# A change to a kernel

A Trainium2 kernel in Tile. Each change is traced through the code before it is run; then its result is given, and at the end why.

## The inputs

From the reference program:

~~~python
D_MODEL = 1024
BATCH = 1
SEQ = 128
DEPTH = 2
DEC_BATCH = 1
DEC_SEQ = 512
PAST_LEN = 128
GRID_W = 64
N_EVEN = (DEPTH + 1) // 2
N_ODD = DEPTH // 2
N_MOD = 9
D_FF = 2816
EPS = 1e-6
CONV_CH = D_MODEL // 2
CONV_W = 31
HG_HEADS = 4
HG_KDIM = 128
HG_VDIM = 128
HG_WIDTH = HG_HEADS * HG_KDIM
HG_CHUNK = 64
EVEN_IN = 2 * CONV_CH + 5 * HG_WIDTH
EVEN_MIX = CONV_CH + HG_HEADS * HG_VDIM
N_HEADS = 16
N_KV_HEADS = 4
HEAD_DIM = 64
GROUP = N_HEADS // N_KV_HEADS
WINDOW = 128
BLOCK = 128
ODD_IN = (N_HEADS + 2 * N_KV_HEADS) * HEAD_DIM
ROPE_AX = HEAD_DIM // 2
ROPE_BASE = 10000.0
kernel_name = 'hybrid_diffusion_conv_hgrn2_swa_step'
F32 = jnp.float32
_drawn_inputs = setup_inputs
def setup_inputs(seed: int = 0) -> dict:
    key = jax.random.key(seed)
    ks = jax.random.split(key, 26)
    nrm = lambda k, shape, s: jax.random.normal(k, shape, F32) * s
    return {
        'x_prompt': nrm(ks[0], (BATCH, SEQ, D_MODEL), 1.0),
        'x_sample': nrm(ks[1], (DEC_BATCH, DEC_SEQ, D_MODEL), 1.0),
        'c': nrm(ks[2], (DEC_BATCH, D_MODEL), 1.0),
        'state_hgrn': nrm(ks[3], (DEC_BATCH, N_EVEN, 2, HG_HEADS, HG_KDIM, HG_VDIM), 0.5),
        'cache_k': nrm(ks[4], (DEC_BATCH, N_ODD, PAST_LEN, N_KV_HEADS, HEAD_DIM), 1.0),
        'cache_v': nrm(ks[5], (DEC_BATCH, N_ODD, PAST_LEN, N_KV_HEADS, HEAD_DIM), 1.0),
        'c_ctx': nrm(ks[6], (D_MODEL,), 1.0),
        'w_mod': nrm(ks[7], (DEPTH, D_MODEL, N_MOD * D_MODEL), 0.5 * D_MODEL ** -0.5),
        'b_mod': nrm(ks[8], (DEPTH, N_MOD * D_MODEL), 0.02),
        'norm_g': 1.0 + nrm(ks[9], (DEPTH, 3, D_MODEL), 0.05),
        'ffn_w_in': nrm(ks[10], (DEPTH, 2, D_MODEL, 2 * D_FF), D_MODEL ** -0.5),
        'ffn_w_out': nrm(ks[11], (DEPTH, 2, D_FF, D_MODEL), D_FF ** -0.5),
        'ev_w_in': nrm(ks[12], (N_EVEN, D_MODEL, EVEN_IN), D_MODEL ** -0.5),
        'ev_w_out': nrm(ks[13], (N_EVEN, EVEN_MIX, D_MODEL), EVEN_MIX ** -0.5),
        'conv_w': nrm(ks[14], (N_EVEN, CONV_W, CONV_CH), CONV_W ** -0.5),
        'conv_b': nrm(ks[15], (N_EVEN, CONV_CH), 0.02),
        'conv_ln_g': 1.0 + nrm(ks[16], (N_EVEN, CONV_CH), 0.05),
        'conv_ln_b': nrm(ks[17], (N_EVEN, CONV_CH), 0.02),
        'hg_lb_raw': nrm(ks[18], (2, DEPTH + 1, HG_WIDTH), 0.5),
        'hg_norm_g': 1.0 + nrm(ks[19], (N_EVEN, HG_VDIM), 0.05),
        'od_w_in': nrm(ks[20], (N_ODD, D_MODEL, ODD_IN), D_MODEL ** -0.5),
        'od_w_out': nrm(ks[21], (N_ODD, N_HEADS * HEAD_DIM, D_MODEL), (N_HEADS * HEAD_DIM) ** -0.5),
        'q_norm_g': 1.0 + nrm(ks[22], (N_ODD, HEAD_DIM), 0.05),
        'k_norm_g': 1.0 + nrm(ks[23], (N_ODD, HEAD_DIM), 0.05),
        'sinks': nrm(ks[24], (N_ODD, N_HEADS), 0.5),
    }
def setup_inputs(seed=0):
    import zlib
    import numpy as np
    out = dict(_drawn_inputs(seed))
    spreads = {}
    factors = {'state_hgrn': 8.0,
     'cache_k': 4.079,
     'cache_v': 3.157,
     'conv_b': 8.0,
     'conv_ln_g': 6.819,
     'conv_ln_b': 8.0,
     'hg_norm_g': 7.774,
     'q_norm_g': 8.0,
     'sinks': 64.0}
    for name, (base, spread) in spreads.items():
        noise = np.random.default_rng([zlib.crc32(name.encode()), seed]).standard_normal(out[name].shape)
        drawn = base * np.exp(spread * noise) if base else spread * noise
        out[name] = __import__('jax').numpy.asarray(drawn.astype(out[name].dtype))
    for name, factor in factors.items():
        out[name] = (out[name] * factor).astype(out[name].dtype)
    return out
~~~

## The kernel

This version passes the check below. Parts that the changes do not touch are left out, as marked.

~~~python
import collections
from contextlib import ExitStack
import concourse.bass as bass
import concourse.tile as tile
from concourse import mybir
from concourse._compat import with_exitstack
F32 = mybir.dt.float32
F32R = mybir.dt.float32r
I32 = mybir.dt.int32
U8 = mybir.dt.uint8
AF = mybir.ActivationFunctionType
ALU = mybir.AluOpType
AX = mybir.AxisListType
P = 128
D = 1024
KD = D // P
TP, TS = 128, 512
T = TP + TS
# ... lines 19 to 25 stand in the diff
CONV_W = 31
N_PAIRS, N_SLOTS, N_WIDE = 16, 18, 6
WIDE = T + 45
AHEAD = 400
# ... lines 30 to 36 stand in the diff
ODD_START = (1, 1, 0, 0)
LAG, GROUPS = 1, (1, 2, 1)
STEP, NORM_STEP = 2800, 3500
SPLIT_AHEAD = 100
EPS = 1e-6
EVEN_ORDER = "b0 a0 a1 q0 s0 c1 g0 q1 d0 s1 c2 g1 c3 n0 q2 d1 s2 v1 g2 q3 d2 s3 g3 x0 e0 m06 d3 m68".split()
NEG = -1.0e30
R_COND, R_BMOD, R_NG, R_CB, R_CG, R_CLB, R_LB, R_HG, R_QK, R_CW = 0, 16, 160, 208, 212, 216, 220, 244, 245, 247
N_ROWS = 371
def segments(c0, n):
    out = []
    if c0 < TP:
        out.append((c0, min(TP, c0 + n) - c0, 0))
    s = max(c0, TP)
# ... lines 51 to 56 stand in the diff
class Trunk:
    def __init__(self, ctx, tc, i, o):
        self.tc, self.nc, self.i, self.o = tc, tc.nc, i, o
# ... lines 60 to 67 stand in the diff
        self.held = {}
        self.tmp = pool("tmp", 3)
        self.small = pool("small", 2)
        self.psum = ctx.enter_context(tc.tile_pool(name="psum", bufs=1, space=bass.MemoryType.PSUM))
        self.fillers, self.points = [], []
# ... lines 73 to 78 stand in the diff
        j = self.free_pairs.pop(0)
        self.held[name] = ("pair", j)
        return self.slots.tile([P, 2, T], dtype, tag=f"pair{j}", name=name)
    def two(self, name, dtype):
        if self.free_pairs:
            t = self.pair(name, dtype)
            return t[:, 0], t[:, 1]
        self.held[name] = ("two", None)
        return self.slot(f"{name}hi", dtype), self.slot(f"{name}lo", dtype)
    def slot(self, name, dtype=F32, n=T):
        assert name not in self.held, name
        if n > T:
            j = next(j for j in self.free_slots if j < N_WIDE)
            self.free_slots.remove(j)
            self.held[name] = ("slot", j)
            return self.slots.tile([P, WIDE], dtype, tag=f"slot{j}", name=name)[:, :n]
        never = float("inf")
        halves = [x for x in self.halves if x[2] == dtype]
        age = {"half": self.freed["half", halves[0][0], halves[0][1]] if halves else never,
               "slot": self.freed["slot", self.free_slots[0]] if self.free_slots else never,
               "pair": self.freed["pair", self.free_pairs[0]] if self.free_pairs else never}
        order = ("slot", "half", "pair")
        if self.spread_out:
            order = sorted(order, key=age.get) if dtype == F32 else ("slot", "half", "pair")
            if dtype == F32 and len(self.free_slots) <= KEPT:
                order = sorted(("half", "pair"), key=age.get) + ["slot"]
        kind = next(k for k in order if age[k] < never)
        if kind == "slot":
            j = next((j for j in self.free_slots if j >= N_WIDE and not self.spread_out), self.free_slots[0])
            self.free_slots.remove(j)
            self.held[name] = ("slot", j)
            return self.slots.tile([P, WIDE if j < N_WIDE else T], dtype, tag=f"slot{j}", name=name)[:, :n]
        if kind == "half":
            half = halves[0]
            self.halves.remove(half)
        else:
            j = self.free_pairs.pop(0)
            t = self.slots.tile([P, 2, T], dtype, tag=f"pair{j}", name=name)
            half = (j, 0, dtype, t)
            self.halves.append((j, 1, dtype, t))
            self.freed["half", j, 1] = self.freed["pair", j]
        self.held[name] = ("half", half)
        return half[3][:, half[1], :n]
    def free(self, *names):
        for name in names:
            kind, j = self.held.pop(name)
            if kind == "two":
                self.free(f"{name}hi", f"{name}lo")
                continue
            if kind == "all":
                self.free(*j)
                continue
            self.clock += 1
            if kind == "half":
                self.halves.append(j)
                self.freed["half", j[0], j[1]] = self.clock
                kind, j = "pair", j[0]
                both = [x for x in self.halves if x[0] == j]
                if len(both) < 2:
                    continue
                self.halves = [x for x in self.halves if x[0] != j]
            self.freed[kind, j] = self.clock
            (self.free_slots if kind == "slot" else self.free_pairs).append(j)
    def banks(self, n_mm, n_acc=0, n_mod=0):
        n_aux = 8 - n_mm - n_acc - n_mod
        self.bank, b = {}, 0
        for kind, n in (("mod", n_mod), ("mm", n_mm), ("acc", n_acc), ("aux", n_aux)):
            self.bank[kind] = list(range(b, b + n))
            b += n
    def ps(self, kind, name):
        ring = self.bank[kind]
        ring.append(ring.pop(0))
        return self.psum.tile([P, 512], F32, tag=f"bank{ring[-1]}", name=name)
    def mm(self, name):
        return self.ps("mm", name)
    def aux(self, name):
        return self.ps("aux", name)
    def fill(self, n=1):
# ... lines 157 to 165 stand in the diff
    def constants(self):
        nc, c, i = self.nc, self.const, self.i
        self.ident = c.tile([P, P], F32, name="ident")
        nc.sync.dma_start(out=self.ident, in_=i["ident"])
        self.one = c.tile([P, 1], F32, name="one")
        nc.gpsimd.memset(self.one, 1.0)
        self.zero = c.tile([P, 1], F32, name="zero")
        nc.gpsimd.memset(self.zero, 0.0)
        self.eps = c.tile([P, 1], F32, name="eps")
        nc.gpsimd.memset(self.eps, EPS)
        self.eps5 = c.tile([P, 1], F32, name="eps5")
        nc.gpsimd.memset(self.eps5, 1e-5)
        self.ones_d = c.tile([P, 1], F32, name="ones_d")
        nc.gpsimd.memset(self.ones_d, 1.0 / D)
# ... lines 180 to 190 left out
        self.modv = [c.tile([P, 9, KD, 2], F32, name=f"modv{l}") for l in range(2)]
        self.modA = c.tile([P, 6, KD, 2], F32, name="modA")
# ... lines 193 to 198 left out
        ps = self.aux(f"vps{b}")
        nc.tensor.transpose(ps[:, 0:n], vr[0:n, :], self.ident[0:n, 0:n])
        nc.scalar.copy(out=self.vecs[:, b * P:b * P + n], in_=ps[:, 0:n])
        self.free(f"vr{b}")
    def load_x(self):
        nc, i = self.nc, self.i
        self.xt = self.xp.tile([P, KD, T], F32, name="x")
        self.X = [self.xt[:, k, :] for k in range(KD)]
        rows = []
        for b in range(NB):
            src = i["x_prompt"][0] if b == 0 else i["x_sample"][0, (b - 1) * P:b * P, :]
# ... lines 210 to 216 left out
    def transpose_x(self, rows):
        nc = self.nc
        sums = self.small.tile([P, 16], F32, tag="rs", name="xsum", bufs=4)
        for b in range(NB):
            for h in range(2):
                sq = self.tmp.tile([P, 512], F32, tag="tmp", name="xsq")
                nc.scalar.activation(out=sq, in_=rows[b][h], func=AF.Square,
                                     accum_out=sums[:, h * NB + b:h * NB + b + 1])
                ps = self.mm(f"xps{b}_{h}")
                for j in range(4):
                    nc.tensor.transpose(ps[:, j * P:(j + 1) * P], rows[b][h][:, j * P:(j + 1) * P], self.ident)
                nc.vector.tensor_copy(self.xt[:, h * 4:h * 4 + 4, b * P:(b + 1) * P],
                                      ps.rearrange("p (j t) -> p j t", t=P))
                self.free(f"xr{b}_{h}")
        r = self.small.tile([P, 16], F32, tag="rs", name="r_x", bufs=4)
        r = r[:, 0:NB]
        nc.vector.tensor_tensor(out=r, in0=sums[:, 0:NB], in1=sums[:, NB:2 * NB], op=ALU.add)
# ... lines 234 to 243 stand in the diff
        self.cond32 = self.slot("cond32", n=KD * 32).rearrange("p (k c) -> p k c", c=32)
        nc.gpsimd.memset(self.cond32, 0.0)
        nc.gpsimd.memset(self.pick, 0.0)
        nc.gpsimd.memset(self.pick[:, 1:2], 1.0)
        for c in range(2):
            for out in (self.cond32, self.cond):
                nc.scalar.activation(out=out[:, :, c], in_=self.vecs[:, R_COND + c * KD:R_COND + (c + 1) * KD],
                                     func=AF.Silu)
    def mod_piece(self, l, slot, q):
        nc = self.nc
        ps = self.aux(f"mps{l}_{slot}_{q}")
        for kh in range(2):
            raw = self.load_w(self.i["w_mod"][l, kh * 512:(kh + 1) * 512, slot * D + q * 256:slot * D + (q + 1) * 256],
                              f"wm{l}_{slot}_{q}_{kh}")
            for j in range(4):
                nc.tensor.matmul(ps[32 * j:32 * j + 32, 0:256], lhsT=self.cond32[:, kh * 4 + j, :], rhs=raw[:, j, :],
                                 start=(kh == 0), stop=(kh == 1), tile_position=(0, 32 * j), skip_group_check=True)
        sb = self.tmp.tile([P, 512], F32, tag="tmp", name=f"msb{l}_{slot}_{q}")[:, 0:256]
        nc.scalar.copy(out=sb, in_=ps[:, 0:256])
        for t in range(2):
            nc.tensor.transpose(ps[:, 256 + t * P:256 + (t + 1) * P], sb[:, t * P:(t + 1) * P], self.ident)
        ks = slice(2 * q, 2 * q + 2)
        nc.vector.tensor_reduce(out=self.modv[l][:, slot, ks, :],
                                in_=ps[:, 256:512].rearrange("p (t j c) -> p t c j", j=4, c=32)[:, :, 0:2, :],
                                axis=AX.X, op=ALU.add)
        self.mod_use(l, slot, ks)
    def mod_step(self, l, slot, k):
# ... lines 271 to 274 left out
        for c in range(2):
            for j in range(2):
                acc, part = self.mod_acc[l, slot][c][j], w[:, 0, j * 512:(j + 1) * 512]
                col = self.cond[:, k, c:c + 1]
# ... lines 279 to 282 left out
    def mod_sum(self, l, slot):
        nc = self.nc
        ps = self.ps("mod", f"mps{l}_{slot}")
        acc = self.mod_acc.pop((l, slot))
# ... lines 287 to 292 left out
        sb = self.tmp.tile([P, 512], F32, tag="tmp", name=f"msb{l}_{slot}")[:, 0:256]
        nc.scalar.copy(out=sb, in_=ps[:, 0:256])
        for t in range(2):
            nc.tensor.transpose(ps[:, 256 + t * P:256 + (t + 1) * P], sb[:, t * P:(t + 1) * P], self.ident)
        src = ps[:, 256:512].rearrange("p (t j c) -> p j t c", j=4, c=32)[:, :, :, 0:2]
        nc.vector.tensor_copy(self.modv[l][:, slot].rearrange("p (j t) c -> p j t c", t=2), src)
        self.mod_use(l, slot, slice(0, KD))
    def mod_use(self, l, slot, ks):
        nc = self.nc
        m = self.modv[l][:, slot, ks, :]
        nk = ks.stop - ks.start
        wide = lambda r: (self.vecs[:, r + ks.start:r + ks.stop].rearrange("p (k o) -> p k o", o=1)
                          .to_broadcast([P, nk, 2]))
        nc.vector.tensor_tensor(out=m, in0=m, in1=wide(R_BMOD + l * 72 + slot * KD), op=ALU.add)
        i, kind = divmod(slot, 3)
        n = l * 3 + i
        if kind == 1:
            nc.vector.scalar_tensor_tensor(out=self.modA[:, n, ks], in0=m, scalar=1.0, in1=wide(R_NG + n * KD),
                                           op0=ALU.add, op1=ALU.mult)
        if kind == 2:
            nc.vector.tensor_scalar(out=self.modG[:, n, ks], in0=m, scalar1=(1.0 if i == 1 else 0.5), scalar2=None,
# ... lines 314 to 322 stand in the diff
            nc.scalar.activation(out=self.acc[:, c0:c0 + n], in_=self.X[0][:, c0:c0 + n], func=AF.Square)
            return
        if k >= KD - self.apart:
            if c == 0:
                self.accs.append(self.slot(f"apart{k}"))
            a = self.accs[k - KD + self.apart]
            nc.scalar.activation(out=a[:, c0:c0 + n], in_=self.X[k][:, c0:c0 + n], func=AF.Square)
            return
        sq = self.tmp.tile([P, 512], F32, tag="tmp", name="sq")
        nc.scalar.activation(out=sq[:, 0:n], in_=self.X[k][:, c0:c0 + n], func=AF.Square)
        nc.gpsimd.tensor_tensor(out=self.acc[:, c0:c0 + n], in0=self.acc[:, c0:c0 + n], in1=sq[:, 0:n], op=ALU.add)
    def rstd(self, sq_tiles, blocks, scale_col, eps, name, eng=None):
        nc = self.nc
        ps = self.aux(f"rs_{name}")
        m = len(blocks)
        for j, t0 in enumerate(blocks):
            for a, (s, s0) in enumerate(sq_tiles):
                nc.tensor.matmul(ps[:, j:j + 1], lhsT=s[:, t0 - s0:t0 - s0 + P], rhs=scale_col,
                                 start=(a == 0), stop=(a == len(sq_tiles) - 1), skip_group_check=True)
        r = self.small.tile([P, 16], F32, tag="rs", name=f"r_{name}", bufs=4)
        if eng:
            nc.scalar.activation(out=r[:, 0:m], in_=ps[:, 0:m], func=AF.Identity, bias=eps)
            self.inv_root(r[:, 0:m], r[:, 0:m], 1.0, name, eng)
        else:
            nc.scalar.activation(out=r[:, 0:m], in_=ps[:, 0:m], func=AF.Sqrt, bias=eps)
            nc.vector.reciprocal(out=r[:, 0:m], in_=r[:, 0:m])
        return r
    def inv_root(self, r, x, scale, name, eng=None):
# ... lines 351 to 354 left out
        tt = lambda out, a, b: eng.tensor_tensor(out=out, in0=a, in1=b, op=ALU.mult)
        nc.vector.tensor_scalar(out=y.bitcast(I32), in0=x.bitcast(I32), scalar1=-0.5, scalar2=float(0x5F1FFFF9),
                                op0=ALU.mult, op1=ALU.add)
        def add_times(out, a, c, b):
            if eng is nc.vector:
                eng.scalar_tensor_tensor(out=out, in0=a, scalar=c, in1=b, op0=ALU.add, op1=ALU.mult)
            else:
                eng.tensor_scalar(out=a, in0=a, scalar1=c, scalar2=None, op0=ALU.add)
# ... lines 363 to 365 left out
        eng.tensor_scalar(out=t, in0=t, scalar1=-0.703952253, scalar2=0.703952253 * 2.38924456,
                          op0=ALU.mult, op1=ALU.add)
        tt(y, t, y)
        tt(t, y, y)
        tt(t, t, x)
# ... lines 371 to 385 stand in the diff
    def norm_apply(self, n, c, pb, ks):
        nc = self.nc
        c0, w = CHUNKS[c]
        shift = self.modv[n // 3][:, 3 * (n % 3)]
        for k in ks:
            if c == 0:
                self.hhi[k], self.hlo[k] = self.two(f"h{k}", F32R)
            t = self.tmp.tile([P, 512], F32, tag="tmp", name="nt")
            for s0, sn, g in segments(c0, w):
                a = slice(s0 - c0, s0 - c0 + sn)
                b = slice(s0, s0 + sn)
                nc.vector.scalar_tensor_tensor(out=t[:, a], in0=self.X[k][:, b], scalar=self.modA[:, n, k, g:g + 1],
                                               in1=pb[:, a], op0=ALU.mult, op1=ALU.mult)
                nc.scalar.activation(out=self.hhi[k][:, b], in_=t[:, a], func=AF.Identity,
                                     bias=shift[:, k, g:g + 1])
# ... lines 401 to 407 stand in the diff
        nk, w = ap.shape[0] // P, ap.shape[1]
        with self.tc.high_priority(offset=AHEAD):
            raw = self.rawp.tile([P, KD * P], F32, tag="raw", name=f"raw_{name}")[:, 0:nk * w]
            raw = raw.rearrange("p (k m) -> p k m", m=w)
            self.nc.sync.dma_start(out=raw, in_=ap.rearrange("(k p) m -> p k m", p=P))
        return raw
    def split_w(self, raw, name):
# ... lines 415 to 421 stand in the diff
    def split_w_slots(self, raw, name):
        nk = raw.shape[1]
        view = lambda a: a.rearrange("p (k m) -> p k m", m=P)
        parts, names = ([], []), []
        with self.tc.high_priority(offset=AHEAD):
            def slot():
                names.append(f"{name}_{len(names)}")
                return view(self.slot(names[-1], F32R))
            a = min(nk, 5)
# ... lines 431 to 434 left out
            rest = nk - a
# ... lines 436 to 444 left out
        self.held[name] = ("all", names)
        return parts
    def split_x(self, src, hi, lo):
        nc = self.nc
        nc.scalar.copy(out=hi, in_=src)
        nc.vector.tensor_tensor(out=lo, in0=src, in1=hi.bitcast(F32), op=ALU.subtract)
    def product(self, *args):
        run(self.product_steps(*args))
    def product_steps(self, ps, w, x, c0, n):
        nc = self.nc
        (whi, wlo), (xhi, xlo) = w, x
        nk = len(xhi)
        for k in range(nk):
            terms = ((whi, xhi), (whi, xlo), (wlo, xhi))
            for j, (a, b) in enumerate(terms):
                self.last_mm = nc.tensor.matmul(ps, lhsT=a[k], rhs=b[k][:, c0:c0 + n],
                                                start=(k == 0 and j == 0), stop=(k == nk - 1 and j == 2))
            yield
    def ffn_first(self, l, which, j):
        w = self.i["ffn_w_in"][l, which]
        return [(w[:, o + j * P:o + (j + 1) * P], f"w{nm}{l}{which}_{j}") for nm, o in (("g", 0), ("u", DFF))]
    def prefetch(self):
        for ap, name in self.upcoming:
            self.ready[name] = self.split_w_slots(self.load_w(ap, name), name)
        self.upcoming = []
    def weights(self, ap, name):
        return self.ready.get(name) or self.split_w(self.load_w(ap, name), name)
# ... lines 472 to 518 stand in the diff
                xs = self.X[m][:, s0:s0 + sn]
                nc.vector.scalar_tensor_tensor(out=xs, in0=ps[:, s0 - c0:s0 - c0 + sn],
# ... lines 521 to 527 stand in the diff
                self.tick()
        if final:
            self.apart = APART[len(xhi)]
        tail, slotted = TAILS[len(xhi)] if final and not last else (0, 0)
        if tail:
            self.prefetch()
        for m in range(KD - tail):
            wt = weights(m)
            for c in range(2):
                yield from tile_chunk(m, c, wt)
            if final and last:
                self.store_y(m)
            self.point()
        if tail:
            ms = range(KD - tail, KD)
            wts = [weights(m, j < slotted) for j, m in enumerate(ms)]
            if tail < KD:
                self.root_table(self.X[KD - tail - 1][:, 0:1])
            for m, wt in zip(ms, wts):
                yield from tile_chunk(m, 0, wt)
            pb = self.norm_stats(n + 1, 0)
# ... lines 549 to 560 stand in the diff
    def store_y(self, m):
        nc, o = self.nc, self.o
        if m > 1:
            self.free(f"y{m - 2}")
        y = self.slot(f"y{m}")
        for c, (c0, n) in enumerate(CHUNKS):
            ps = self.aux(f"yp{m}_{c}")
            for t in range(c0, c0 + n, P):
                nc.tensor.transpose(ps[:, t - c0:t - c0 + P], self.X[m][:, t:t + P], self.ident)
            if c == 0:
                nc.scalar.copy(out=y[:, c0:c0 + n], in_=ps[:, 0:n])
# ... lines 572 to 578 left out
        for t0, n in CHUNKS:
# ... lines 580 to 587 left out
    def project_tokens(self, w_ap, dst, name):
        nc = self.nc
        ws = [self.split_w(self.load_w(w_ap[kh * 512:(kh + 1) * 512, :], f"{name}{kh}"), f"{name}{kh}")
              for kh in range(2)]
        for b in (3, 4, 0, 1, 2):
            ps = self.mm(f"pt_{name}{b}")
            for k in range(KD):
                hi, lo = (a[k % 4] for a in ws[k // 4])
# ... lines 596 to 605 left out
    def even_constants(self):
# ... lines 607 to 613 left out
        raw = self.vecs[:, R_LB:R_LB + 24].rearrange("p (d j h) -> p d j h", d=2, j=3)
# ... lines 615 to 636 left out
        col = lambda j: self.vecs[:, R_CW + j * 4 + ct:R_CW + j * 4 + ct + 1]
# ... lines 638 to 672 left out
    def background(self, last=False):
# ... lines 674 to 691 left out
    def drain(self, jobs, last):
# ... lines 693 to 698 left out
        for c0, n in chunks:
# ... lines 700 to 707 left out
        acc = self.slot("cacc", n=T + 15)
# ... lines 709 to 720 left out
        for t0, n in CHUNKS:
# ... lines 722 to 737 left out
        for ps, t0, n in self.project(wq, f"q{h}"):
# ... lines 739 to 752 left out
        for ps, t0, n in self.project(w[:, 3072 + h * P:3072 + (h + 1) * P], f"g{h}"):
# ... lines 754 to 756 left out
    def hgrn_scan(self, h, qf, gates):
# ... lines 758 to 767 left out
        ks = self.slot(f"ks{h}")
# ... lines 769 to 815 left out
        jobs = [(0, 0), (1, 0), (0, 1), (0, 2), (0, 3), (1, 4), (1, 3), (1, 2)]
# ... lines 817 to 877 left out
        for t0, n in ((0, 512), (512, 128)):
            pb = self.aux(f"hgb{h}_{t0}")
# ... lines 880 to 883 left out
    def even_mixer(self, n):
# ... lines 885 to 899 left out
        for step in EVEN_ORDER:
            kind, j = step[0], int(step[1:])
            if kind == "b":
                first = values(0), self.conv_tile(0, w, True)
# ... lines 904 to 922 left out
            elif kind == "x":
                self.free_h()
            elif kind == "m":
                k0, k1 = int(step[1]), int(step[2])
                if k1 == KD:
                    self.banks(6, 0, 1)
                run(self.mix_out(self.i["ev_w_out"][0], n, k0, k1, names))
            else:
                self.scans.append((j, self.hgrn_scan(j, qf[j], gs)))
    def mix_out(self, w, n, k0, k1, names):
        hi, lo = zip(*[self.two(f"m{k}", F32R) for k in range(k0, k1)])
        for k in range(k0, k1):
            self.split_x(self.mix[k], hi[k - k0], lo[k - k0])
# ... lines 936 to 941 stand in the diff
        nc.sync.dma_start(out=self.sink, in_=i["sinks"].to_broadcast([P, 16]))
        self.nsink = c.tile([P, 16], F32, name="nsink")
        nc.vector.tensor_scalar(out=self.nsink, in0=self.sink, scalar1=-1.0, scalar2=None, op0=ALU.mult)
    def rope(self, x, name):
        nc = self.nc
# ... lines 947 to 949 left out
        nc.vector.tensor_tensor(out=sw, in0=sw, in1=self.sin, op=ALU.mult)
        nc.gpsimd.tensor_tensor(out=s, in0=s, in1=self.cos, op=ALU.mult)
        nc.vector.tensor_tensor(out=s, in0=s, in1=sw, op=ALU.add)
        self.free(f"sw_{name}")
    def odd_tables(self):
        nc = self.nc
        self.band = self.pair("band").rearrange("p d t -> p (d t)")[:, 0:768]
# ... lines 957 to 960 left out
    def odd_values(self, w):
        nc, o = self.nc, self.o
        pairs = [self.slot(f"av{j}", n=512) for j in range(3)]
# ... lines 964 to 967 left out
    def odd_keys(self, w, i, fine=False):
# ... lines 969 to 986 left out
        for t0, n in CHUNKS:
            pb = self.aux(f"kb{i}_{t0}")
# ... lines 989 to 994 left out
        nk = self.slot(f"nk{i}", n=P)
        nc.scalar.copy(out=nk, in_=pk[:, 0:P])
# ... lines 997 to 1005 left out
        for e in range(2):
            own, other = slice(64 * e, 64 * e + 64), slice(64 - 64 * e, 128 - 64 * e)
            for src, c0, n in runs:
                if c0 < 0:
                    hi, lo = kpr[:, e, 0, :], kpr[:, e, 1, :]
                else:
                    hi, lo = khi[e][:, c0:c0 + n], klo[e][:, c0:c0 + n]
# ... lines 1013 to 1020 left out
        sq = self.tmp.tile([P, 512], F32, tag="tmp", name=f"sq_{name}")
# ... lines 1022 to 1042 left out
        st = [self.slot(f"qs{i}_{e}", F32R) for e in range(2)]
# ... lines 1044 to 1055 left out
        (khi, klo, kpr), (st, r), ke = self.keys[i // 4], self.q[i], (i // 2) % 2
# ... lines 1057 to 1097 left out
    def attend_values(self, i, b):
# ... lines 1099 to 1101 left out
            self.po, self.pp = self.ps("acc", f"ao{i}"), self.ps("acc", f"aop{i}")
            self.mix[i] = self.slot(f"am{i}")
        for j, vi in enumerate(vb):
            for e in range(2):
                g = (2 * i + e) // 4
                c = slice(64 * e, 64 * e + 64)
                nc.tensor.matmul(self.pp[c, 0:P] if b == 0 else self.po[c, (b - 1) * P:b * P],
                                 lhsT=self.v[vi][:, g * 64:(g + 1) * 64], rhs=self.sc[2 * i + e, b][:, j * P:(j + 1) * P],
                                 start=(j == 0), stop=(j == len(vb) - 1), tile_position=(0, 64 * e),
                                 skip_group_check=True)
# ... lines 1112 to 1116 left out
    def attend_sums(self, i):
# ... lines 1118 to 1120 left out
        nc.scalar.copy(out=rw.rearrange("p (b d) -> p b d", d=64),
                       in_=sm.rearrange("p (b o) -> p b o", o=1).to_broadcast([P, 2 * NB, 64]))
        for t0, n in CHUNKS:
            pb = self.aux(f"ab{i}_{t0}")
# ... lines 1125 to 1130 left out
    def odd_mixer(self, n):
        w = self.i["od_w_in"][0]
        self.mix, self.keys, self.q, self.st, self.sc = [None] * KD, {}, {}, {}, {}
# ... lines 1134 to 1136 left out
        for part in ODD_START:
# ... lines 1138 to 1161 left out
        for t in range(-LAG, KD * NB + 2):
# ... lines 1163 to 1165 left out
            if t > NB and t % NB == 1:
                step(lambda i, b: self.attend_sums(i), t - 2, 0)
        run(fill)
# ... lines 1169 to 1171 left out
        run(self.mix_out(self.i["od_w_out"][0], n, KD // 2, KD, names))
    def run(self):
        with self.tc.high_priority(offset=FIRST):
            self.constants()
            self.vec_block(0)
            self.conditions()
            self.vec_block(1)
# ... lines 1179 to 1218 stand in the diff
    Trunk(ctx, tc, ins, outs).run()
_PASS = ["x_prompt", "x_sample", "state_hgrn", "cache_k", "cache_v", "w_mod", "ffn_w_in", "ffn_w_out", "ev_w_in",
         "ev_w_out", "od_w_in", "od_w_out", "sinks"]
_OUTS = {"y_prompt": (1, 128, 1024), "y_sample": (1, 512, 1024), "new_state": (1, 1, 2, 4, 128, 128),
         "new_k": (1, 1, 128, 4, 64), "new_v": (1, 1, 128, 4, 64)}
def _constants():
# ... lines 1225 to 1264 left out
~~~

## The check

Each version is built for the chip and then run in the instruction-level simulator with its race detector on. The run must end, and the outputs must be finite and agree with the reference within bounds. A version can fail by a data race, a semaphore race, a deadlock, NaN or inf, wrong values, a read of memory that it has not written, or a refusal by the build. The simulator fills memory that was never written with NaN and refuses most reads of bytes that still belong to an earlier tile. Tile gives a tile its slot at its first write; tiles of one tag take their slots in the order in which the code first writes them, while other ready work may be reordered; a deadlock over slots is found when the kernel is built.

## Change 1, to the kernel above

~~~diff
--- before.py
+++ after.py
@@ -19,7 +19,9 @@
 CH = 384
 CHUNKS = ((CH, T - CH), (0, CH))
 DFF = 2816
-PARTS = ((0, 8), (8, 8), (16, 6))
+HALVES = ((320, 320), (0, 320))
+HW = 320
+PARTS = ((0, 6), (6, 6), (12, 6), (18, 4))
 HEADS = 4
 LEVELS = 7
 NB = T // P
@@ -30,7 +32,9 @@
 FIRST = 100000
 PE_TICKS = 0.32
 TAILS = {6: (3, 2), 4: (4, 3), 2: (7, 6)}
-EARLY, EARLY_TILES = 0, 2
+START_PAIRS = 3
+IN_SHARE = 0.4
+POST_AHEAD = 200
 KEPT = 10
 APART = {6: 2, 4: 3, 2: 4}
 SKIP = 2
@@ -51,6 +55,10 @@
     if c0 + n > s:
         out.append((s, c0 + n - s, 1))
     return out
+def cut(n):
+    return CHUNKS if n % 3 == 1 else HALVES
+def blocks(c0, w):
+    return [min(t, c0 + w - P) for t in range(c0, c0 + w, P)]
 def run(steps):
     for _ in steps:
         pass
@@ -60,8 +68,9 @@
         pool = lambda name, bufs: ctx.enter_context(tc.tile_pool(name=name, bufs=bufs))
         self.const = pool("const", 1)
         self.xp = pool("xp", 1)
-        self.rawp = pool("raw", 6)
-        self.wp = pool("w", 3)
+        self.rawp = pool("raw", 4)
+        self.wp = pool("w", 6)
+        self.stp = pool("st", 6)
         self.slots = pool("slots", 1)
         self.free_slots, self.free_pairs, self.halves = list(range(N_SLOTS)), list(range(N_PAIRS)), []
         self.freed, self.clock, self.spread_out = collections.defaultdict(int), 0, False
@@ -73,6 +82,8 @@
         self.upcoming, self.ready, self.mod_acc = [], {}, {}
         self.scans, self.norm = [], []
         self.hhi, self.hlo = [None] * KD, [None] * KD
+        self.full, self.B, self.operand = {}, {}, []
+        self.early = {}
         self.banks(6, 0, 1)
     def pair(self, name, dtype=F32):
         assert name not in self.held, name
@@ -157,9 +168,14 @@
         for _ in range(n):
             if self.fillers:
                 self.fillers.pop(0)()
-    def plan(self, n, points, skip):
-        points -= skip
-        self.points = [0] * skip + [-(-n * (p + 1) // points) + (-n * p // points) for p in range(points)]
+    def plan(self, n, shares):
+        total, at, done = sum(shares), 0.0, 0
+        self.points = []
+        for share in shares:
+            at += share
+            upto = min(n, int(n * at / total + 0.999))
+            self.points.append(upto - done)
+            done = upto
     def point(self):
         if self.points:
             self.fill(self.points.pop(0))
@@ -234,10 +250,12 @@
         nc.scalar.activation(out=r, in_=r, func=AF.Sqrt, scale=1.0 / D, bias=self.eps)
         nc.vector.reciprocal(out=r, in_=r)
         pb = []
-        for c, (c0, w) in enumerate(CHUNKS):
+        for c, (c0, w) in enumerate(HALVES):
             pb.append(self.ps("acc", f"nb0_{c}"))
-            for b in range(c0 // P, (c0 + w) // P):
-                self.spread(r[:, b:b + 1], pb[c][:, b * P - c0:b * P - c0 + P])
+            for b in range(NB):
+                t0, t1 = max(b * P, c0), min(b * P + P, c0 + w)
+                if t0 < t1:
+                    self.spread(r[:, b:b + 1], pb[c][:, t0 - c0:t1 - c0], t0 - b * P)
         return pb
     def conditions(self):
         nc = self.nc
@@ -314,9 +332,8 @@
                                     op0=ALU.mult)
     def mod_slot(self, l, slot):
         return [(lambda k=k: self.mod_step(l, slot, k)) for k in range(KD)] + [lambda: self.mod_sum(l, slot)]
-    def square_into(self, k, c):
-        nc = self.nc
-        c0, n = CHUNKS[c]
+    def square_into(self, k, c0, n, c):
+        nc = self.nc
         if k == 0:
             if c == 0:
                 self.acc, self.accs = self.slot("acc"), []
@@ -371,15 +388,22 @@
         eng.tensor_scalar(out=u, in0=t, scalar1=0.375 * scale, scalar2=-1.25 * scale, op0=ALU.mult, op1=ALU.add)
         tt(u, u, t)
         add_times(r, u, 1.875 * scale, y)
-    def spread(self, col, out):
-        self.nc.tensor.transpose(out, col.to_broadcast([P, P]), self.ident)
+    def spread(self, col, out, first=0):
+        n = out.shape[1]
+        if n == P:
+            self.nc.tensor.transpose(out, col.to_broadcast([P, P]), self.ident)
+        else:
+            self.nc.tensor.matmul(out, lhsT=col.to_broadcast([P, P]), rhs=self.ident[:, first:first + n], start=True,
+                                  stop=True, skip_group_check=True)
     def norm_stats(self, n, c):
-        c0, w = CHUNKS[c]
-        blocks = list(range(c0, c0 + w, P))
-        r = self.rstd([(a, 0) for a in (self.acc, *self.accs)], blocks, self.ones_d, self.eps, f"n{n}_{c}")
+        c0, w = cut(n)[c]
+        starts = blocks(c0, w)
+        r = self.rstd([(a, 0) for a in (self.acc, *self.accs)], starts, self.ones_d, self.eps, f"n{n}_{c}")
         pb = self.mm(f"nb{n}_{c}")
-        for j, t0 in enumerate(blocks):
-            self.spread(r[:, j:j + 1], pb[:, t0 - c0:t0 - c0 + P])
+        done = c0
+        for j, t0 in enumerate(starts):
+            self.spread(r[:, j:j + 1], pb[:, done - c0:t0 + P - c0], done - t0)
+            done = t0 + P
         if c == 1:
             self.free("acc", *[f"apart{k}" for k in range(KD - self.apart, KD)])
         return pb
@@ -401,7 +425,52 @@
                 nc.vector.scalar_tensor_tensor(out=self.hlo[k][:, b], in0=t[:, a], scalar=shift[:, k, g:g + 1],
                                                in1=self.hhi[k][:, b].bitcast(F32), op0=ALU.add, op1=ALU.subtract)
     def norm_chunk(self, n, c):
-        self.norm_apply(n, c, self.norm_stats(n, c), range(KD))
+        self.norm_part(n, c, self.norm_stats(n, c), range(KD))
+    def norm_part(self, n, c, pb, ks):
+        if n % 3 == 1:
+            self.norm_apply(n, c, pb, ks)
+        else:
+            for q in range(ks.start // 2, ks.stop // 2):
+                self.norm_pair(n, c, pb, q)
+    def norm_pair(self, n, c, pb, q):
+        nc = self.nc
+        t0, w = HALVES[c]
+        shift = self.modv[n // 3][:, 3 * (n % 3)]
+        if c == 0:
+            self.full[q] = self.pair(f"hf{q}").rearrange("p d t -> p (d t)")
+        f = self.full[q].rearrange("p (c t) -> p c t", t=HW)
+        for k, col in ((q, (0, 1)[c]), (q + 4, (3, 2)[c])):
+            for s0, sn, g in segments(t0, w):
+                a = slice(s0 - t0, s0 - t0 + sn)
+                nc.vector.scalar_tensor_tensor(out=f[:, col, a], in0=self.X[k][:, s0:s0 + sn],
+                                               scalar=self.modA[:, n, k, g:g + 1], in1=pb[:, a],
+                                               op0=ALU.mult, op1=ALU.mult)
+                nc.scalar.activation(out=f[:, col, a], in_=f[:, col, a], func=AF.Identity, bias=shift[:, k, g:g + 1])
+        def parts(name, src):
+            hi, lo = (self.slot(f"{name}{p}{q}", F32R) for p in ("hi", "lo"))
+            view = lambda a: a.rearrange("p (c t) -> p c t", t=HW)
+            self.split_x(src, view(hi), view(lo))
+            self.operand += [f"{name}hi{q}", f"{name}lo{q}"]
+            return [(hi[:, c * HW:(c + 1) * HW], lo[:, c * HW:(c + 1) * HW]) for c in range(2)]
+        if c == 0:
+            self.B["11", q], self.B["21", q] = parts("bc", f[:, 0:4:3])
+            return
+        flat = self.full[q]
+        t = self.slot(f"t13_{q}"), self.slot(f"t24_{q}")
+        nc.vector.tensor_tensor(out=t[0], in0=flat[:, HW:3 * HW], in1=flat[:, 0:2 * HW], op=ALU.subtract)
+        nc.gpsimd.tensor_tensor(out=t[1][:, 0:HW], in0=t[0][:, HW:], in1=f[:, 0], op=ALU.add)
+        nc.gpsimd.tensor_tensor(out=t[1][:, HW:], in0=f[:, 3], in1=t[1][:, 0:HW], op=ALU.subtract)
+        view = lambda a: a.rearrange("p (c t) -> p c t", t=HW)
+        self.B["T1", q], self.B["T3", q] = parts("tc", view(t[0]))
+        b = self.slot(f"bd{q}", F32R)
+        self.operand.append(f"bd{q}")
+        self.B["22", q] = b[:, 0:HW], b[:, HW:]
+        self.split_x(f[:, 2], *self.B["22", q])
+        self.B["T2", q], self.B["T4", q] = parts("td", view(t[1]))
+        self.free(f"hf{q}", f"t13_{q}", f"t24_{q}")
+    def free_operand(self):
+        self.free(*self.operand)
+        self.operand = []
     def free_h(self):
         self.free(*[f"h{k}" for k in range(KD)])
     def load_w(self, ap, name):
@@ -415,7 +484,7 @@
         nc = self.nc
         nk, w = raw.shape[1:]
         with self.tc.high_priority(offset=SPLIT_AHEAD):
-            hi, lo = (self.wp.tile([P, KD * P], F32R, tag=f"w{t}", name=f"w{t}_{name}")[:, 0:nk * w]
+            hi, lo = (self.wp.tile([P, KD * P], F32R, tag="w", name=f"w{t}_{name}")[:, 0:nk * w]
                       .rearrange("p (k m) -> p k m", m=w) for t in ("hi", "lo"))
             self.split_x(raw, hi, lo)
         return [hi[:, k] for k in range(nk)], [lo[:, k] for k in range(nk)]
@@ -472,47 +541,123 @@
     def done(self, name):
         if self.ready.pop(name, None):
             self.free(name)
+    def pair_raw(self, l, which, j):
+        return [self.load_w(*x) for x in self.ffn_first(l, which, j)]
     def ffn(self, l, which, n, last):
-        nc = self.nc
         w_out = self.i["ffn_w_out"][l, which]
+        pairs = {}
+        mm = self.bank["mm"]
+        ring = {"b": mm[0:3], "c": mm[3:5], "a": mm[5:6]}
+        g = {}
+        def bank(kind, name):
+            ring[kind].append(ring[kind].pop(0))
+            return self.psum.tile([P, 512], F32, tag=f"bank{ring[kind][-1]}", name=name)[:, 0:HW]
+        def start(j):
+            pairs[j] = dict(done=set(), raw=self.early.pop(j, None) or self.pair_raw(l, which, j))
+        def do(j, i):
+            if j not in pairs:
+                start(j)
+            self.strassen(pairs[j], j, i, bank, g)
+        jobs, ends = [], {}
         for part, (f0, fn) in enumerate(PARTS):
-            ghi, glo = [], []
-            def weights(j):
-                return [(self.weights(*x), x[1]) for x in self.ffn_first(l, which, j)]
-            def tile_chunk(j, w, c):
-                (wg, gname), (wu, uname) = w
-                c0, cw = CHUNKS[c]
-                if c == 0:
-                    hi, lo = self.two(f"g{j}", F32R)
-                    ghi.append(hi)
-                    glo.append(lo)
-                hi, lo = ghi[j - f0], glo[j - f0]
-                pg, pu = self.mm("pg")[:, :cw], self.mm("pu")[:, :cw]
-                self.product(pg, wg, (self.hhi, self.hlo), c0, cw)
-                self.product(pu, wu, (self.hhi, self.hlo), c0, cw)
-                s = self.tmp.tile([P, 512], F32, tag="tmp", name="sil")[:, 0:cw]
-                nc.scalar.activation(out=s, in_=pg, func=AF.Silu)
-                nc.vector.tensor_tensor(out=s, in0=s, in1=pu, op=ALU.mult)
-                self.split_x(s, hi[:, c0:c0 + cw], lo[:, c0:c0 + cw])
-                if c == 1:
-                    self.done(gname)
-                    self.done(uname)
-                    self.point()
-            for j in range(f0, f0 + fn):
-                w = weights(j)
-                for c in range(2):
-                    tile_chunk(j, w, c)
-            if part == 2:
-                self.free_h()
-            run(self.project_out(w_out[f0 * P:(f0 + fn) * P, :], ghi, glo, n, final=(part == 2), last=last))
-            self.free(*[f"g{j}" for j in range(f0, f0 + fn)])
+            js = list(range(f0, f0 + fn))
+            if part == 0:
+                first = js[:START_PAIRS]
+                jobs += [(j, i) for j in first for i in (1, 2)]
+                jobs += [(first[0], i) for i in (5, 6, 3, 7)]
+                for j, nxt in zip(first, first[1:]):
+                    jobs += [(nxt, 5), (j, 4), (nxt, 6), (nxt, 3), (nxt, 7)]
+                nxt = js[START_PAIRS]
+                jobs += [(nxt, 1), (first[-1], 4)] + [(nxt, i) for i in (5, 6, 2, 7, 3, 4)]
+                js = js[START_PAIRS + 1:]
+            jobs += [(j, i) for j in js for i in (1, 5, 6, 2, 7, 3, 4)]
+            ends[len(jobs)] = part
+        for at, (j, i) in enumerate(jobs):
+            do(j, i)
+            if i == 4:
+                self.point()
+                if (l, which, j) in self.pieces:
+                    self.mod_piece(*self.pieces.pop((l, which, j)))
+                    if not self.pieces:
+                        self.free("cond32")
+            if at + 1 in ends:
+                part = ends[at + 1]
+                f0, fn = PARTS[part]
+                if part == len(PARTS) - 1:
+                    self.free_operand()
+                js = range(f0, f0 + fn)
+                run(self.project_out(w_out[f0 * P:(f0 + fn) * P, :], [g[j][0] for j in js], [g[j][1] for j in js], n,
+                                     final=(part == len(PARTS) - 1), last=last))
+                self.free(*[f"g{j}" for j in js])
+        if not last:
+            self.norm_chunk(n + 1, 1)
+    def strassen(self, p, j, i, bank, g):
+        nc = self.nc
+        (gate, up) = p["raw"]
+        a11, a12, a21, a22 = gate[:, 0:4], gate[:, 4:8], up[:, 0:4], up[:, 4:8]
+        def summed(name, x, y, op):
+            t = self.slot(f"{name}_{j}", n=512).rearrange("p (k m) -> p k m", m=P)
+            nc.vector.tensor_tensor(out=t, in0=x, in1=y, op=op)
+            p[name] = t
+            return t
+        with self.tc.high_priority(offset=SPLIT_AHEAD):
+            if i == 5:
+                src = summed("S1", a21, a22, ALU.add)
+            elif i == 6:
+                src = summed("S2", p["S1"], a11, ALU.subtract)
+            elif i == 7:
+                src = summed("S3", a11, a21, ALU.subtract)
+            elif i == 3:
+                src = summed("S4", a12, p["S2"], ALU.subtract)
+            else:
+                src = {1: a11, 2: a12, 4: a22}[i]
+            w = self.wp.tile([P, KD * P], F32R, tag="w", name=f"ws{i}_{j}").rearrange("p (k m) -> p k m", m=P)
+            self.split_x(src, w[:, 0:4], w[:, 4:8])
+            if i == 6:
+                self.free(f"S1_{j}")
+            elif i == 7:
+                self.free(f"S3_{j}")
+            elif i == 3:
+                self.free(f"S2_{j}", f"S4_{j}")
+        kind = {1: "b", 6: "b", 7: "b", 4: "b", 5: "c", 3: "c", 2: "a"}[i]
+        if i in (1, 5, 2):
+            p[kind] = bank(kind, f"p{kind}")
+        ps = p[kind]
+        x = {1: "11", 2: "21", 3: "22", 4: "T4", 5: "T1", 6: "T2", 7: "T3"}[i]
+        for k in range(4):
+            xhi, xlo = self.B[x, k]
+            for t, (a, b) in enumerate(((w[:, k], xhi), (w[:, k], xlo), (w[:, 4 + k], xhi))):
+                nc.tensor.matmul(ps, lhsT=a, rhs=b, start=(i in (1, 5, 2) and k == 0 and t == 0),
+                                 stop=(k == 3 and t == 2), skip_group_check=True)
+        with self.tc.high_priority(offset=POST_AHEAD):
+            if i in (1, 5, 6):
+                p[i] = t = self.stp.tile([P, HW], F32, tag="st", name=f"st{i}")
+                nc.scalar.copy(out=t, in_=ps)
+            elif i == 4:
+                nc.vector.tensor_tensor(out=p[1], in0=p[1], in1=ps, op=ALU.mult)
+                self.hidden(g, j, 0, p[1])
+            else:
+                t = p[{2: 1, 7: 5, 3: 6}[i]]
+                nc.vector.tensor_tensor(out=t, in0=t, in1=ps, op=ALU.add)
+                if i != 7:
+                    nc.scalar.activation(out=t, in_=t, func=AF.Silu)
+                if i == 3 and 7 in p["done"] or i == 7 and 3 in p["done"]:
+                    nc.vector.tensor_tensor(out=p[6], in0=p[6], in1=p[5], op=ALU.mult)
+                    self.hidden(g, j, 1, p[6])
+        p["done"].add(i)
+    def hidden(self, g, j, c, s):
+        if j not in g:
+            g[j] = self.two(f"g{j}", F32R)
+        hi, lo = g[j]
+        t0 = HALVES[c][0]
+        self.split_x(s, hi[:, t0:t0 + HW], lo[:, t0:t0 + HW])
     def project_out(self, w, xhi, xlo, n, final, last=False):
         nc = self.nc
         def weights(m, slotted=False):
             raw = self.load_w(w[:, m * P:(m + 1) * P], f"o{n}_{m}")
             return (self.split_w_slots if slotted else self.split_w)(raw, f"o{n}_{m}")
         def tile_chunk(m, c, wt):
-            c0, cw = CHUNKS[c]
+            c0, cw = cut(n + 1)[c]
             ps = self.mm("po")[:, :cw]
             yield from self.product_steps(ps, wt, (xhi, xlo), c0, cw)
             for s0, sn, g in segments(c0, cw):
@@ -521,7 +666,7 @@
                                                scalar=self.modG[:, n, m, g:g + 1], in1=xs,
                                                op0=ALU.mult, op1=ALU.add)
             if final and not last:
-                self.square_into(m, c)
+                self.square_into(m, c0, cw, c)
             if self.scans or self.norm:
                 self.pe_time += cw * 3 * len(xhi) * PE_TICKS
                 self.dve_time += cw + 120
@@ -549,12 +694,11 @@
             k = 0
             for j, (m, wt) in enumerate(zip(ms, wts)):
                 k1 = (KD * (j + 1)) // tail
-                self.norm_apply(n + 1, 0, pb, range(k, k1))
+                self.norm_part(n + 1, 0, pb, range(k, k1))
                 yield from tile_chunk(m, 1, wt)
                 if j < slotted:
                     self.free(f"o{n}_{m}")
                 k = k1
-            self.norm_chunk(n + 1, 1)
     def root_table(self, after):
         r = self.small.tile([P, 16], F32, tag="rs", name="root", bufs=4)
         self.nc.scalar.activation(out=r[:, 0:1], in_=after, func=AF.Sqrt, scale=0.0, bias=self.eps)
@@ -936,6 +1080,8 @@
             self.free(names[k])
         yield from self.project_out(w[k0 * P:k1 * P, :], hi, lo, n, final=(k1 == KD))
         self.free(*[f"m{k}" for k in range(k0, k1)])
+        if k1 == KD:
+            self.norm_chunk(n + 1, 1)
     def odd_constants(self):
         nc, c, i = self.nc, self.const, self.i
         self.sink = c.tile([P, 16], F32, name="sink")
@@ -1179,40 +1325,37 @@
             rows = self.load_x()
         self.bank = {"mm": [1, 2, 3, 4], "acc": [5, 6], "aux": [0, 7]}
         pb = self.transpose_x(rows)
-        for q in range(4):
+        for j, q in enumerate((0, 2, 1, 3)):
+            if j == 3:
+                self.early[0] = self.pair_raw(0, 0, 0)
             for s in (1, 0):
                 self.mod_piece(0, s, q)
-            if q == EARLY:
-                for j in range(EARLY_TILES):
-                    self.upcoming += self.ffn_first(0, 0, j)
-                self.prefetch()
-            for c in range(2):
-                self.norm_apply(0, c, pb[c], (2 * q, 2 * q + 1))
-        self.free("cond32")
+            if j % 2:
+                for c in range(2):
+                    for k in (j - 1, j):
+                        self.norm_pair(0, c, pb[c], k)
         self.banks(6, 0, 1)
         slots = lambda l, which: [f for s in which for f in self.mod_slot(l, s)]
-        points = sum(fn for _, fn in PARTS) + 3 * KD - TAILS[PARTS[-1][1]][0]
-        for l, which, mods in ((0, 0, [(0, (2, 4, 3, 5, 7, 6, 8))]), (0, 1, [(1, (1, 0, 2, 4, 3))]),
+        pieces = [((0, 0), (0, 2)), ((0, 1), (0, 8)), ((1, 0), (1, 2))]
+        self.pieces = {(*at, j): (*what, j) for at, what in pieces for j in range(4)}
+        shares = [x for part, (f0, fn) in enumerate(PARTS) for x in
+                  [IN_SHARE] * fn + [1.0] * (KD if part < len(PARTS) - 1 else KD - TAILS[fn][0])]
+        for l, which, mods in ((0, 0, [(0, (4, 3, 5, 7, 6))]), (0, 1, [(1, (1, 0, 4, 3))]),
                                (1, 0, [(1, (5, 7, 6, 8))]), (1, 1, [])):
             for ml, ms in mods:
                 self.fillers += slots(ml, ms)
             if (l, which) == (0, 0):
                 self.fillers.append(lambda: (self.vec_block(2), self.even_constants(), self.odd_constants()))
-            for j in range(KD, len(self.fillers) - 1, KD + 1):
-                self.fillers[j:j + 2] = self.fillers[j + 1], self.fillers[j]
-            self.plan(len(self.fillers), points, SKIP if l + which else 0)
+            self.plan(len(self.fillers), shares)
             if (l, which) == (0, 0):
                 w = self.i["ev_w_in"][0]
                 self.upcoming = [(w[:, c:c + P], nm) for c, nm in ((512, "cg0"), (0, "ca0"))]
             if (l, which) == (1, 0):
                 self.upcoming = [(self.i["od_w_in"][0][:, 1024:1024 + P], "ok0")]
-            if (l, which) == (0, 1):
-                self.upcoming = self.ffn_first(1, 0, 0)
             if (l, which) == (1, 1):
                 self.banks(6)
             self.ffn(l, which, 3 * l + 2 * which, (l, which) == (1, 1))
             if which == 0:
-                self.upcoming = self.ffn_first(l, 1, 0)
                 (self.even_mixer, self.odd_mixer)[l](3 * l + 1)
 @with_exitstack
 def trunk_kernel(ctx: ExitStack, tc: tile.TileContext, ins, outs):
~~~

### Trace

1. The hunks in order.
- Constants: `HALVES`, four `PARTS`, `START_PAIRS = 3`; `EARLY` is removed.
- `cut`, `blocks`: per-norm token chunks.
- Pools: `raw` goes from 6 to 4 buffers, `w` becomes one tag with 6, and `st` is new with 6.
- `full`, `B`, `operand`, `early`: new host state.
- `plan`: weighted shares.
- `transpose_x`, `spread`, `norm_stats`: 320-column halves with partial blocks in PSUM.
- `square_into`: takes explicit columns.
- `norm_pair`: pair `hf`, slots `bc`, `t13`, `t24`, `tc`, `bd`, `td`.
- `split_w`: both parts under tag `w`.
- `ffn`, `strassen`, `hidden`: a seven-product schedule on banks b (3), c (2), a (1), with S1 to S4 in slots.
- `project_out`, `mix_out`: `cut`, and `norm_chunk` moved after the frees.
- `run`: piece order 0, 2, 1, 3, early raw tiles, mod pieces inside the FFN.

2. Partial spreads. For c0=320, w=320, `blocks` gives 320, 448, 512. The last spread has done=576 and first=64, and writes pb[:, 256:320] from `ident[:, 64:128]`; the output column is r[64+n], token 576+n. For c0=0 the starts are 0, 128, 192, again with first=64. In `transpose_x`, b=2 is cut at 320 with first 64 and 0. `start=True` clears bits and not data, as the Trainium skill's PSUM page states, so neighbouring columns survive.

3. Algebra. `f` columns are B11, B12, B22, B21. `flat[HW:3*HW] - flat[0:2*HW]` gives T1=B12-B11 and T3=B22-B12; then T2=T3+B11 and T4=B21-T2. `f[:, 0:4:3]` picks B11 and B21. Bank b holds P1, then P1+P6, then +P7, then +P4; bank c holds P5, then P5+P3. `p[1]`=P1+P2 is the gate of chunk 0, bank b after 4 its up; `p[6]` and `p[5]` are gate and up of chunk 1. `hidden` writes c=0 at token 320. Values agree.

4. Conditioning. Pieces q=0,2 give k=0,1,4,5, which `norm_pair` 0 and 1 need; q=1,3 give the rest. Piece (0,2,j) runs after job (j,4) for j=0..3, before `project_out` of part 0. Slots 4,3,5,7,6 come from fillers and slot 8 from the next FFN. `plan` has one share per `point()`, and its last share reaches n. With tail 7 the ranges pair into q=0 at (1,2), 1 at (3,4), 2 at (5,6), 3 at (6,8), so every q is made once.

5. Space. `raw` drops two 4096-byte tiles, `w` stays at 24576 bytes, and `st` adds 6 × 1280 = 7680 bytes. The net is -512 bytes.

6. `st` and banks. By (1,5) six `st` tiles exist: P1 of 0, 1, 2, P5 and P6 of 0, and P5 of 1. The seventh, in (1,6), follows (0,4), which ends P1 of 0. Bank c for (2,5) reuses that of (0,5), ended by (0,3). The first bank b returns for (3,1), after (0,4). None of these waits points forward.

7. Raw tiles. The job list begins `(0,1) (0,2) (1,1) (1,2) (2,1) (2,2)`, then `(0,5) (0,6) (0,3) (0,7)`. `start(j)` loads gate and up, so the `raw` order is gate0, up0 (early), four mod tiles, gate1, up1, gate2, up2. The mod tiles pass through the two remaining slots and are released. Then gate0, up0, gate1, up1 fill all four slots. Question: what must finish before gate2 gets one?

8. Readers of gate0 are the splits of (0,1) and (0,2), then S2 (a11), S3 (a11) and S4 (a12). Up0 is also read by the split of a22 for (0,4). The w order is #1 (0,1), #2 (0,2), #3 (1,1), #4 (1,2), #5 (2,1), #6 (2,2), #7 (0,5). Tiles of one tag are first written in code order, so #7 cannot be written before #5, and #5 needs gate2. Up0 and up1 therefore cannot be the ones released. The sums, however, write slot storage on VectorE, not `w`, so S1 to S4 of pair 0 might run ahead and release gate0. That depends on where they are placed.

9. Placement of the sums. At this point `spread_out` is False as initialised, so the order is slot, half, pair. Of 18 slots `cond32` holds one; the x rows are freed. For q=0,1, `norm_pair` keeps 14 operand slots, and its two temporaries per q return, leaving 3 free. `bchi2`, `bclo2`, `bchi3` take those, and the other operands go into pair halves. Free slots: 0. The F32 temporaries of q=2 and q=3 each occupy both halves of one pair and give it back whole, so no F32 half remains.

10. (0,5): S1_0 opens a fresh pair, half 0, leaving half 1 in `halves`. (0,6): S2_0 takes half 1; `self.free(f"S1_{j}")` returns half 0 of the same tile. (0,3): S4_0 calls `slot` and gets `halves[0]`, that same half 0. Its write must follow all reads of S1_0, which include `split_x(src, w[:, 0:4], w[:, 4:8])` of job (0,5), that is w #7.

11. The cycle: gate2's DMA waits for a raw slot; gate0 is not released until S4_0 has read a12; S4_0 waits for the split of S1_0 into w #7; w #7 comes after w #5; w #5 is the split of gate2's a11. For gate1: S2_0 and S4_0 return a pair, S3_0 uses another and returns it, g0 takes one, and S1_1 opens a new pair, half 0. S4_1 then falls on S1_1's half and waits for the split of (1,5), also behind #5. So all four raw tiles stay held.

12. Could a free slot break this? Three free slots outside the six wide ones, or a spare F32 half, would put S4_0 elsewhere. The start-up lines between 210 and 216 are left out, but 28 operands plus `cond32` exceed 18 slots anyway, and another holder only makes slots scarcer. A spare F32 half would need earlier spill beyond 18 slots; ten x rows, `cond32` and a `vr` tile do not reach that. High priority on loads does not change order within a tag.

13. Remaining places: the longer-held `cond32` costs one slot in the even mixer, whose total cannot be formed from printed lines; `hf` needs a whole free pair at the mixer tails, also not countable. Both come later in construction, yet would raise in Python before scheduling if they failed; nothing printed shows that.

14. Weighing: algebra, chunks, banks and space hold. The shortage of raw tiles with three pairs opened at once closes a cycle through the reused half and the `w` tag order. It lies on every schedule, so the forecast is a slot deadlock found when the kernel is built.

Verdict before the run: it deadlocks (chance of passing: 22 in 100).

### Result

The version deadlocked.

~~~text
DeadlockException: Deadlock detected!
Tile raw_wg00_2_602 (needed by I-603, InstDMACopy from kernel.py::481) is waiting for a slot of tag 'raw' of pool 'raw' (bufs=4); all of that tag's slots are held by raw_wg00_0_424, raw_wg00_1_562, raw_wu00_0_426, raw_wu00_1_564.
Tile vr2_5206 (needed by I-5207, InstDMACopy from kernel.py::214) is waiting for a slot of tag 'slot12' of pool 'slots' (bufs=1); all of that tag's slots are held by bchi2_472.
Tile mask0_5212 (needed by I-5213, InstDMACopy from kernel.py::755) is waiting for a slot of tag 'slot13' of pool 'slots' (bufs=1); all of that tag's slots are held by bclo2_473.
If the tiles on a line above must be live at the same time, raise bufs= for their tag or give some of them another tag.
  line 1404, in kernel: with tile.TileContext(nc) as tc:
~~~

## Trying a fix

Step 11 found this fault. The message's `raw_wg00_2_602` is its gate2, and the four holders 424, 426, 562 and 564 are its gates and ups of pairs 0 and 1. Products 1 and 2 read only the gate, so the repair loads each up at product 5.

~~~diff
--- before.py
+++ after.py
@@ -554,8 +554,10 @@
             return self.psum.tile([P, 512], F32, tag=f"bank{ring[kind][-1]}", name=name)[:, 0:HW]
         def start(j):
-            pairs[j] = dict(done=set(), raw=self.early.pop(j, None) or self.pair_raw(l, which, j))
+            pairs[j] = dict(done=set(), raw=self.early.pop(j, None) or [self.load_w(*self.ffn_first(l, which, j)[0])])
         def do(j, i):
             if j not in pairs:
                 start(j)
+            if i == 5 and len(pairs[j]["raw"]) == 1:
+                pairs[j]["raw"].append(self.load_w(*self.ffn_first(l, which, j)[1]))
             self.strassen(pairs[j], j, i, bank, g)
         jobs, ends = [], {}
@@ -594,5 +596,5 @@
     def strassen(self, p, j, i, bank, g):
         nc = self.nc
-        (gate, up) = p["raw"]
+        gate, up = p["raw"][0], p["raw"][-1]
         a11, a12, a21, a22 = gate[:, 0:4], gate[:, 4:8], up[:, 0:4], up[:, 4:8]
         def summed(name, x, y, op):
~~~

Three gates and up0 fill the four `raw` slots. Up1 at (1,5) follows every read of gate0, and up2 at (2,5) every read of gate1. After (0,4) gate1, gate2 and up1 leave one slot for the conditioning loads. Slot numbering and space stay as they were. The build traced all the code, so no host list ran dry. A left-out mixer part that holds more than four raw tiles, or a numerical fault hidden so far, remains the risk. Chance of passing: 77 in 100.

The patched version passed the check.

The run confirms that the build now orders the whole program and that races, values and the left-out mixer parts, named as a risk, meet the check; it was not run on a chip. The patch cures the fault, with three pairs still opened together and `raw` still at four buffers. It gives up only the early request for `up`, which now stands at product 5 except for `early[0]`.

## Why change 1 failed

The rule that decides the case is the one given with the check: tiles of one tag are first written in code order. A raw tile can therefore get a buffer only if one is free, or if some held tile has no remaining reader that itself waits for that raw tile, directly or through the order of another tag. For gate2 no such buffer existed. The last reads of both ups are splits into `w` that come behind the split of gate2, and both gates wait for `S4_0` and `S4_1`, which must follow splits that stand behind it too. Before the change `weights(j)` loaded each raw tile and passed it at once to its split, its only reader, so no raw tile waited on a later product, and the pool had six buffers.

On a chip. The build stops while the instructions are being ordered, so no program exists and nothing reaches a chip.

The trace in hindsight. The forecast of a deadlock was right. Steps 7 to 11 decided it: raw order, `w` order, and the placement of `S4_0` on the half left by `S1_0`. The message's holders `bchi2_472` in slot12 and `bclo2_473` in slot13 fit the placement in step 9; the half taken by `S4_0` is traced and not named there. Step 12 leaned on left-out lines and closed on a count of rows and operands. The doubts of step 13, `cond32` kept longer and a whole pair needed for `hf`, are settled for construction by the failure on leaving `TileContext`, and the pass of the patched version settles them for the whole check. It also bears out what step 14 held of algebra, chunks, banks and space.

To carry over. When a reordered job list opens several work items before finishing one, list each ring's tiles in first-write order. For each tile that finds its ring full, check that at least one held buffer has no remaining reader that waits for that tile, directly or through the order of another ring. Include temporaries placed on a half whose earlier reader writes into that other ring.
